# A change to a kernel

A Trainium2 kernel in Tile. Each change is traced through the code before it is run; then its result is given, and at the end why.

## The inputs

From the reference program:

~~~python
D_MODEL = 1024
BATCH = 1
SEQ = 128
DEPTH = 2
DEC_BATCH = 1
DEC_SEQ = 512
PAST_LEN = 128
GRID_W = 64
HEAD_DIM = 64
N_EVEN = (DEPTH + 1) // 2
N_ODD = DEPTH // 2
H_A = 8
Q_RANK = 256
KV_RANK = 128
NOPE_A = 64
ROPE_A = 32
V_A = 64
QK_A = NOPE_A + ROPE_A
H_B = 8
NA_ROWS = 8
NA_COLS = 16
H_C = 8
KV_C = 2
H_D = 8
KV_D = 2
SWA_HALF = 128
QBLOCK = 128
ROPE_THETA = 10000.0
EPS = 1e-6
NEG_INF = -1e30
EVEN_SPLITS = (Q_RANK, KV_RANK, ROPE_A, H_A * V_A, H_B * HEAD_DIM, H_B * HEAD_DIM, H_B * HEAD_DIM, H_B * HEAD_DIM)
EVEN_IN = sum(EVEN_SPLITS)
EVEN_MIX = H_A * V_A + H_B * HEAD_DIM
ODD_SPLITS = (H_C * HEAD_DIM, KV_C * HEAD_DIM, KV_C * HEAD_DIM, H_C * HEAD_DIM, H_D * HEAD_DIM, KV_D * HEAD_DIM, KV_D * HEAD_DIM, H_D * HEAD_DIM)
ODD_IN = sum(ODD_SPLITS)
ODD_MIX = H_C * HEAD_DIM + H_D * HEAD_DIM
kernel_name = 'hybrid_diffusion_prefix_trunk_step'
~~~

## The kernel

This version passes the check below. Parts that the changes do not touch are left out, as marked.

~~~python
from contextlib import ExitStack
import numpy as np
import concourse.bass as bass
import concourse.tile as tile
from concourse import mybir
from concourse._compat import with_exitstack
F32 = mybir.dt.float32
F32R = mybir.dt.float32r
AF = mybir.ActivationFunctionType
OP = mybir.AluOpType
AX = mybir.AxisListType
PSUM = bass.MemoryType.PSUM
DRAM = bass.MemoryType.DRAM
D = 1024
EPS = 1e-6
BIG = 1e30
BB = (2900, 2950, 2600, 2950)
EFILL = 3750
BUDA = 1150
CF0, CF1 = 6000, 3250
BUDC0, BUDC1 = 2000, 1900
BUDD0, BUDD = 950, 1100
NGD = 2
NW, NRAW = 9, 4
C_G, C_B, C_NAQ, C_NAK, C_MQ, C_MK, N_COLS = 0, 16, 64, 65, 66, 67, 68
R_QA, R_KVA, R_NAK, R_MQ, R_MK = 0, 256, 384, 512, 576
R_GQ, R_GK, R_SQ, R_SK, R_SINK, N_ROWS = 640, 768, 896, 1024, 1152, 1160
@with_exitstack
def trunk_kernel(ctx: ExitStack, tc: tile.TileContext, a: dict):
    nc = tc.nc
    V, S, G, T = nc.vector, nc.scalar, nc.gpsimd, nc.tensor
    dma = nc.sync.dma_start
    def pool(name, side="left", bufs=1, space=None):
        kw = dict(name=name, bufs=bufs, reuse_waits="tile")
        if space is not None:
            kw["space"] = space
        else:
            kw["side"] = side
        return tc.alloc_tile_pool(**kw)
    psum = pool("psum", space=PSUM)
    def ps_s():
        return psum.tile([128, 2, 512], F32, tag="S", name="ps_s", bufs=2)
    def ps_t():
        return psum.tile([128, 512], F32, tag="T", name="ps_t", bufs=4)
    def f32(ap):
        return ap.bitcast(F32)
    const = pool("const")
    wp = pool("wp")
    ident = const.tile([128, 128], F32, name="ident")
    cols = const.tile([128, N_COLS], F32, name="cols")
    cT = const.tile([128, 8, 2], F32, name="cT")
    sc = const.tile([128, 8, 32], F32, name="sc")
    bs1 = const.tile([128, 16], F32, name="bs1")
    modS = const.tile([128, 2, 8, 2], F32, name="modS")
    modB = const.tile([128, 2, 8, 2], F32, name="modB")
    modG = const.tile([128, 2, 8, 2], F32, name="modG")
    gcol = const.tile([128, 4], F32, name="gcol")
    S.preload_act_table_set("natural_log_exp_and_others")
    dma(out=cT, in_=a["cT"])
    dma(out=cols, in_=a["cols"])
    dma(out=ident, in_=a["ident"])
    V.memset(sc, 0.0)
    ce = const.tile([128, 8, 2], F32, name="ce")
    S.activation(out=ce, in_=cT, func=AF.Exp, scale=-1.0)
    V.tensor_scalar(out=ce, in0=ce, scalar1=1.0, scalar2=None, op0=OP.add)
    V.reciprocal(out=ce, in_=ce)
    V.tensor_tensor(out=sc[:, :, 0:2], in0=cT, in1=ce, op=OP.mult)
    for l in range(2):
        V.tensor_scalar(out=bs1[:, 8 * l:8 * l + 8], in0=cols[:, C_B + 24 * l + 8:C_B + 24 * l + 16],
                        scalar1=1.0, scalar2=None, op0=OP.add)
    V.tensor_scalar(out=gcol[:, 0:1], in0=cols[:, C_NAQ:C_NAQ + 1], scalar1=-(64 ** -0.5), scalar2=None, op0=OP.mult)
    V.tensor_scalar(out=gcol[:, 1:2], in0=cols[:, C_NAK:C_NAK + 1], scalar1=1.0, scalar2=None, op0=OP.mult)
    V.tensor_scalar(out=gcol[:, 2:3], in0=cols[:, C_MQ:C_MQ + 1], scalar1=-(96 ** -0.5), scalar2=None, op0=OP.mult)
    V.tensor_scalar(out=gcol[:, 3:4], in0=cols[:, C_MK:C_MK + 1], scalar1=1.0, scalar2=None, op0=OP.mult)
    epsc = const.tile([128, 1], F32, name="epsc")
    V.memset(epsc, EPS)
    def rstd(p, ss, n, d, nm, bias=None):
        w = p.tile([128, n], F32, tag="rw" + nm, name="rw", bufs=2)
        y = p.tile([128, n], F32, tag="ry" + nm, name="ry", bufs=2)
        t = p.tile([128, n], F32, tag="rt" + nm, name="rt", bufs=2)
        S.activation(out=y, in_=ss, func=AF.Ln, scale=1.0 / d, bias=epsc if bias is None else bias)
# ... lines 82 to 92 left out
        V.scalar_tensor_tensor(out=y, in0=t, scalar=1.5, in1=y, op0=OP.add, op1=OP.mult)
        return y
    def seg(src, off, n, nseg=1, stride=0):
        X = src.shape[1]
        def f(k):
            return bass.AP(tensor=src.tensor, offset=src.offset + k * 128 * X + off,
                           ap=[[X, 128], [stride, nseg], [1, n]])
        return f
# ... lines 101 to 114 left out
    EARLY = (range(4, 8), range(4))
    LATE = (range(4), range(4, 8))
    def wo_pieces(l):
        return [("WO%d%d" % (l, hf), k) for ks in (EARLY[l], LATE[l]) for hf in range(2) for k in ks]
# ... lines 119 to 122 left out
    def load_raw():
        i = st["load"]
        if i >= len(pieces):
            return
        st["load"] += 1
        c, k = pieces[i]
        f, ns, n = chunks[c]
        if NRAW <= i < 8:
            t = yBt.rearrange("p a n -> p (a n)")[:, 512 * (i - NRAW):512 * (i - NRAW) + 512]
        else:
            t = wp.tile([128, 512], F32, tag="raw", name="raw", bufs=NRAW)
        hold["raw"] = dma(out=t[:, 0:ns * n].rearrange("p (s n) -> p s n", s=ns), in_=f(k)).ins
        raws[i] = t
    hold = {}
    def split_w(dst_hi, dst_lo, src, i):
        S.activation(out=dst_hi, in_=src, func=AF.Copy)
        (V if i % 2 else G).tensor_tensor(out=dst_lo, in0=src, in1=f32(dst_hi), op=OP.subtract)
    def after(key, f):
        with tc.issue_after(hold[key]):
            f()
    wextra = []
    def wtile():
        if wextra:
            p, nm, left = wextra[0]
            wextra[0] = (p, nm, left - 1)
            if left == 1:
                wextra.pop(0)
            return p.tile([128, 2, 512], F32R, name="%s%d" % (nm, left))
        return wp.tile([128, 2, 512], F32R, tag="W", name="W", bufs=NW)
# ... lines 152 to 167 left out
    PASS = ((0, 0), (0, 1), (1, 0))
    def wmod_load(p, l, c0s, n, bufs):
        t = p.tile([128, 8, len(c0s) * n], F32, tag="wm", name="wm", bufs=bufs)
        src = a["w_mod"]
        for i, c0 in enumerate(c0s):
            hold["wm"] = dma(out=t[:, :, i * n:(i + 1) * n],
                in_=bass.AP(tensor=src.tensor, offset=src.offset + l * D * 3 * D + c0,
                            ap=[[3 * D, 128], [128 * 3 * D, 8], [1, n]])).ins
        return t
    def matvec(wm, n, out, ps):
        for r in range(2):
            for g in range(4):
                T.matmul(ps[32 * g:32 * g + 32, 0:n], lhsT=sc[:, 4 * r + g, :], rhs=wm[:, 4 * r + g, 0:n],
                         start=(r == 0), stop=(r == 1))
        S.activation(out=out, in_=ps[:, 0:n], func=AF.Copy)
    def mod_cols(p, ms, ps):
        for u in range(2):
            T.transpose(ps[:, 128 * u:128 * u + 128], ms[:, 128 * u:128 * u + 128], ident)
        mc = p.tile([128, 2, 2], F32, tag="mc", name="mc", bufs=2)
        V.tensor_reduce(out=mc, in_=ps[:, 0:256].rearrange("p (u g v) -> p u v g", u=2, g=4)[:, :, 0:2], axis=AX.X, op=OP.add)
        return mc
    def mod_T(l, j, p, ms, ps):
        mc = mod_cols(p, ms, ps)
        V.tensor_scalar(out=modS[:, l, j, :], in0=mc[:, 0], scalar1=bs1[:, 8 * l + j:8 * l + j + 1],
                        scalar2=cols[:, C_G + 8 * l + j:C_G + 8 * l + j + 1], op0=OP.add, op1=OP.mult)
        V.tensor_scalar(out=modB[:, l, j, :], in0=mc[:, 1], scalar1=cols[:, C_B + 24 * l + j:C_B + 24 * l + j + 1],
                        scalar2=None, op0=OP.add)
    def mod_G(l, i, p, ms, ps):
        mc = mod_cols(p, ms, ps)
        for u in range(2):
            j = 2 * i + u
            V.tensor_scalar(out=modG[:, l, j, :], in0=mc[:, u],
                            scalar1=cols[:, C_B + 24 * l + 16 + j:C_B + 24 * l + 17 + j], scalar2=None, op0=OP.add)
    def gate_rows(l, p, which, tag=None):
        gb = p.tile([128, 1024], F32, tag=tag or "gb%d" % which, name="gb%d" % which, bufs=1)
        for h in range(2):
            ps = ps_t()
            for i in range(4):
                T.transpose(ps[:, 128 * i:128 * i + 128], modG[:, l, 4 * h + i, which:which + 1].to_broadcast([128, 128]),
                            ident)
            copy_ps(gb[:, 512 * h:512 * h + 512], ps)
        return gb
    def xrow(x, t, perm):
        if t == 4:
            return a["x_prompt"]
        src = a["x_sample"]
        if perm:
            return bass.AP(tensor=src.tensor, offset=src.offset + 16 * t * D, ap=[[D, 16], [64 * D, 8], [1, D]])
        return src[128 * t:128 * t + 128, :]
    def norm_rows(p, x):
        j = yBt.rearrange("p a n -> p (a n)")[:, 1536:2560]
        ss = p.tile([128, 1], F32, tag="nss", name="nss", bufs=2)
        S.activation(out=j, in_=x, func=AF.Square, accum_out=ss)
        r = rstd(p, ss, 1, D, "n")
        V.tensor_scalar(out=x, in0=x, scalar1=r, scalar2=None, op0=OP.mult)
    def h_evac(hT, l, j, n0, n, ps, p, v, mix=False):
        sc_, sh_ = modS[:, l, j, v:v + 1], modB[:, l, j, v:v + 1]
        hi, lo = hT[:, j, 0, n0:n0 + n], hT[:, j, 1, n0:n0 + n]
        hold["h"] = S.activation(out=hi, in_=ps, func=AF.Identity, scale=sc_, bias=sh_).ins
        t = p.tile([128, n], F32, tag="h32_%d" % n, name="h32", bufs=2)
        if mix and j % 2:
            S.activation(out=t, in_=ps, func=AF.Identity, scale=sc_, bias=sh_)
        else:
            V.tensor_scalar(out=t, in0=ps, scalar1=sc_, scalar2=sh_, op0=OP.mult, op1=OP.add)
        (V if mix and j % 2 or l == 0 and j == 7 else G).tensor_tensor(out=lo, in0=t, in1=f32(hi), op=OP.subtract)
    def tok_units(hT, t, c, c0, c1, post, last):
        box = {}
        def unit(k0):
            def f():
                if k0 == 0:
                    box["ps"] = ps_t()
                ps = box["ps"]
                for k in (k0, k0 + 1):
                    for i, (x, y) in enumerate(PASS):
                        T.matmul(ps[:, 0:c1 - c0], lhsT=hT[:, k, x, 128 * t:128 * t + 128],
                                 rhs=W[c, k][:, y, c0:c1], start=(k == 0 and i == 0), stop=(k == 7 and i == 2))
                if last:
# ... lines 245 to 250 left out
    def gate_units(hT, c, c0, dst, p, last, bufs=2):
        box = {}
        def unit(hf, k0):
            def f():
                if hf == 0 and k0 == 0:
                    box["g"] = dst()
                if k0 == 0:
                    box["ps"] = ps_t()
                ps, g = box["ps"], box["g"]
                for k in (k0, k0 + 1):
                    for i, (x, y) in enumerate(PASS):
                        T.matmul(ps[:, 0:320], lhsT=W[c, k][:, x, c0:c0 + 128],
                                 rhs=hT[:, k, y, 320 * hf:320 * hf + 320],
                                 start=(k == 0 and i == 0), stop=(k == 7 and i == 2))
                if last and hf == 1:
                    conv()
                    conv()
                if k0 == 6:
                    gs = g[:, 320 * hf:320 * hf + 320]
                    e = p.tile([128, 320], F32, tag="ge", name="ge", bufs=bufs)
# ... lines 271 to 279 left out
    def fill(ns):
        credit[0] += ns
        while len(filler) > rest[0] and credit[0] > 0:
            c, f = filler.pop(0)
            f()
            credit[0] -= c
    def drain():
        rest[0] = 0
        fill(1e9)
        credit[0] = 0.0
    def emit(units):
        for _, f in units:
            f()
    evn = [0]
    def copy_ps(out, in_):
        evn[0] += 1
        if evn[0] % 2:
            V.tensor_copy(out, in_)
        else:
            S.activation(out=out, in_=in_, func=AF.Copy)
    def softmax_fin(P, den, n, w):
        V.reciprocal(out=den, in_=den)
        G.tensor_tensor(out=P, in0=P, in1=den[:, :, None].to_broadcast([128, n, w]), op=OP.mult)
    def gate_mul(y, o, g, perm):
        if perm:
            V.tensor_tensor(out=y.rearrange("p (r c) -> p c r", r=8), in0=o.rearrange("p (c r) -> p c r", r=8),
                            in1=g.rearrange("p (c r) -> p c r", r=8), op=OP.mult)
        else:
            V.tensor_tensor(out=y, in0=o, in1=g, op=OP.mult)
    BANDS = ((0, 3, 0, 768), (0, 4, 3, 256), (2, 6, 8, 384), (3, 6, 12, 0))
    def band_pair(p, Q, KH, KL, Vt, nb, sink, y, g, perm, budget, mid=None, late=False, pre=None):
        Ps, PT = {}, {}
        rden = p.tile([128, 4, 128], F32, tag="rden", name="rden", bufs=1) if late else None
        for e in range(2):
            PT[e] = p.tile([128, 15, 128], F32, tag="PT", name="PT", bufs=2)
        def scores(j):
# ... lines 316 to 322 left out
            for e in range(2):
                T.matmul(s[:, e, 0:w], lhsT=Q[e][:, qs], rhs=KH[e][:, 128 * b0:128 * b1], start=True, stop=False)
            for e in range(2):
                T.matmul(s[:, e, 0:w], lhsT=Q[e][:, qs], rhs=KL[e][:, 128 * b0:128 * b1], start=False, stop=True)
            P = p.tile([128, 2, 512], F32, tag="P", name="P", bufs=3)
            m = p.tile([128, 2], F32, tag="m", name="m", bufs=4)
            den = p.tile([128, 2], F32, tag="den", name="den", bufs=4)
# ... lines 330 to 345 left out
            if sink is not None:
                es = p.tile([128, 2], F32, tag="es", name="es", bufs=4)
# ... lines 348 to 363 left out
        def transp(j):
            P, w = Ps.pop(j)
            if j == 4:
                ps = ps_t()
                for e in range(2):
                    T.transpose(ps[:, 128 * e:128 * e + 128], P[:, e, 0:128], ident)
                pt = p.tile([128, 256], F32, tag="PTp", name="PTp", bufs=1)
                copy_ps(pt, ps[:, 0:256])
                return pt
            for e in range(2):
                ps = ps_t()
                for b in range(w // 128):
                    T.transpose(ps[:, 128 * b:128 * b + 128], P[:, e, 128 * b:128 * b + 128], ident)
                i0 = BANDS[j][2]
                copy_ps(PT[e].rearrange("p b q -> p (b q)")[:, 128 * i0:128 * i0 + w], ps[:, 0:w])
        def prompt_out(pt):
            ps = ps_t()
            for e in range(2):
                T.matmul(ps[64 * e:64 * e + 64, 0:128], lhsT=Vt("p", e), rhs=pt[:, 128 * e:128 * e + 128],
                         start=True, stop=True)
            V.tensor_tensor(out=y(512, 640), in0=ps[:, 0:128], in1=g[:, 512:640], op=OP.mult)
        def norm_gate():
            ps = ps_t()
            for j in range(4):
                T.transpose(ps[:, 128 * j:128 * j + 128], rden[:, j], ident)
            V.tensor_tensor(out=g[:, 0:512], in0=ps, in1=g[:, 0:512], op=OP.mult)
        def out():
            o = ps_t()
            parts = (("c", 0, 2, 0), ("c", 11, 2, 256), (0, 1, 2, 0), (1, 2, 3, 0), (2, 6, 3, 128), (3, 10, 2, 256))
            for i, (kc, i0, nj, q0) in enumerate(parts):
                for e in range(2):
                    T.matmul(o[64 * e:64 * e + 64, q0:q0 + 128 * nj], lhsT=Vt(kc, e),
                             rhs=PT[e][:, i0:i0 + 3 * (nj - 1) + 1:3, :], start=(i == 0), stop=(i == len(parts) - 1),
                             skip_group_check=True)
            gate_mul(y(0, 512), o, g[:, 0:512], perm)
        scores(4)
# ... lines 400 to 423 left out
    class Full:
        def __init__(self, p, npair, prep, score, Vt, y, gates, g0, perm, budget, tail=None):
            self.__dict__.update(locals())
            self.P, self.PT, self.Pp = {}, {}, {}
        def gate(self, i):
            return self.gates[self.g0 + i]
        def s_step(self, h, t):
# ... lines 431 to 433 left out
            P = p.tile([128, 640], F32, tag="P", name="P", bufs=4)
            m = p.tile([128, 1], F32, tag="m", name="m", bufs=4)
            den = p.tile([128, 1], F32, tag="den", name="den", bufs=4)
# ... lines 437 to 442 left out
        def p_step(self, i):
# ... lines 444 to 447 left out
            P = p.tile([128, 2, 128], F32, tag="Pp", name="Pp", bufs=1)
            m = p.tile([128, 2], F32, tag="mp", name="mp", bufs=2)
            den = p.tile([128, 2], F32, tag="denp", name="denp", bufs=2)
# ... lines 451 to 456 left out
        def t_step(self, h, t):
            p = self.p
            if t == 0:
                self.PT[h] = p.tile([128, 5, 512], F32, tag="PT", name="PT", bufs=2)
            PT = self.PT[h]
            P = self.P[h, t]
            ps = ps_t()
            for b in range(4):
                T.transpose(ps[:, 128 * b:128 * b + 128], P[:, 128 * b:128 * b + 128], ident)
            copy_ps(PT[:, 0:4, 128 * t:128 * t + 128], ps.rearrange("p (b q) -> p b q", b=4))
            if t % 2:
                ps = ps_t()
                for u in range(2):
                    T.transpose(ps[:, 128 * u:128 * u + 128], self.P.pop((h, t - 1 + u))[:, 512:640], ident)
                copy_ps(PT[:, 4, 128 * (t - 1):128 * (t + 1)], ps[:, 0:256])
        def pt_step(self, i):
            p = self.p
            P = self.Pp.pop(i)
            ps = ps_t()
            for e in range(2):
                T.transpose(ps[:, 128 * e:128 * e + 128], P[:, e, :], ident)
            pt = p.tile([128, 256], F32, tag="PTp", name="PTp", bufs=1)
            copy_ps(pt, ps[:, 0:256])
            ps = ps_t()
            for e in range(2):
                T.matmul(ps[64 * e:64 * e + 64, 0:128], lhsT=self.Vt(4, 2 * i + e), rhs=pt[:, 128 * e:128 * e + 128],
                         start=True, stop=True)
            V.tensor_tensor(out=self.y[i][:, 512:640], in0=ps[:, 0:128], in1=self.gate(i)[:, 512:640], op=OP.mult)
        def out(self, i):
            o = ps_t()
            for kc in range(5):
                for e in range(2):
                    T.matmul(o[64 * e:64 * e + 64, :], lhsT=self.Vt(kc if kc < 4 else 5, 2 * i + e),
                             rhs=self.PT[2 * i + e][:, kc, :], start=(kc == 0), stop=(kc == 4))
            gate_mul(self.y[i][:, 0:512], o, self.gate(i)[:, 0:512], self.perm)
        def run(self):
# ... lines 493 to 495 left out
            LAG = 2
# ... lines 497 to 519 left out
    def hi_lo(p, hi, lo, src, gain=None):
        if gain is None:
            S.activation(out=hi, in_=src, func=AF.Copy)
            V.tensor_tensor(out=lo, in0=src, in1=f32(hi), op=OP.subtract)
        else:
            S.activation(out=hi, in_=src, func=AF.Copy, scale=gain)
            V.scalar_tensor_tensor(out=lo, in0=src, scalar=gain, in1=f32(hi), op0=OP.mult, op1=OP.subtract)
    def acopy(out, in_, gain=None):
        if gain is None:
            S.activation(out=out, in_=in_, func=AF.Copy)
        else:
            S.activation(out=out, in_=in_, func=AF.Copy, scale=gain)
    def lo_of(out, src, hi, gain=None):
        if gain is None:
            V.tensor_tensor(out=out, in0=src, in1=f32(hi), op=OP.subtract)
        else:
            V.scalar_tensor_tensor(out=out, in0=src, scalar=gain, in1=f32(hi), op0=OP.mult, op1=OP.subtract)
    def q_stack(Q, e, ps, c0, c1, gain):
        a0, a1 = 64 * e, 64 * e + 64
        b0, b1 = 64 - 64 * e, 128 - 64 * e
        gn = None if gain is None else gain[a0:a1]
        acopy(Q[a0:a1, c0:c1], ps[a0:a1], gn)
        lo_of(Q[b0:b1, c0:c1], ps[a0:a1], Q[a0:a1, c0:c1], gn)
    def k_dup(K, e, dst, src, gain=None):
        a0, a1 = 64 * e, 64 * e + 64
        gn = None if gain is None else gain[a0:a1]
        for h0 in (0, 64):
            acopy(dst(K[h0:h0 + 64]), src[a0:a1], gn)
    def transposes(ps, srcs):
        for i, s in enumerate(srcs):
            w = s.shape[1]
            T.transpose(ps[0:w, 128 * i:128 * i + 128], s, ident)
    y0 = pool("y0", side="right")
    yBp = pool("yB", side="right")
    hp = pool("hT0", side="right")
    hT = hp.tile([128, 8, 2, 640], F32R, name="hT")
    yAt = y0.tile([128, 4, 640], F32, name="yAt")
    yBt = yBp.tile([128, 4, 640], F32, name="yBt")
    upraw = yAt.rearrange("p a n -> p (a n)")
    yA = [yAt[:, i, :] for i in range(4)]
    yB = [yBt[:, i, :] for i in range(4)]
    gA = []
    gB = []
    def new_gB():
        gB.append(bp.tile([128, 640], F32, tag="gB", name="gB", bufs=2))
        return gB[-1]
    def new_gA():
        gA.append(ga.tile([128, 640], F32, tag="gA", name="gA", bufs=4))
        return gA[-1]
    sp = pool("start")
    wms = {}
    def start_load(q):
        wms[q] = wmod_load(sp, 0, (1024 + 256 * q, 256 * q), 256, 4)
    xs = []
    for t in range(5):
        x = sp.tile([128, 1024], F32, name="x%d" % t)
        nc.scalar.dma_start(out=x, in_=xrow(None, t, True))
        xs.append(x)
    for t in range(5):
        norm_rows(sp, xs[t])
    for q in range(4):
        start_load(q)
        load_raw()
        load_raw()
    def start_mod(q):
        ps, pc = ps_t(), ps_t()
        ms = sp.tile([128, 512], F32, tag="ms", name="ms", bufs=2)
        matvec(wms.pop(q), 512, ms, ps)
        for u in range(4):
            T.transpose(pc[:, 128 * u:128 * u + 128], ms[:, 128 * u:128 * u + 128], ident)
        mc = sp.tile([128, 4, 2], F32, tag="mc", name="mc", bufs=2)
        V.tensor_reduce(out=mc, in_=pc.rearrange("p (u g v) -> p u v g", u=4, g=4)[:, :, 0:2], axis=AX.X, op=OP.add)
        for i in range(2):
            j = 2 * q + i
            V.tensor_scalar(out=modS[:, 0, j, :], in0=mc[:, i], scalar1=bs1[:, j:j + 1],
                            scalar2=cols[:, C_G + j:C_G + j + 1], op0=OP.add, op1=OP.mult)
            V.tensor_scalar(out=modB[:, 0, j, :], in0=mc[:, 2 + i], scalar1=cols[:, C_B + j:C_B + j + 1],
                            scalar2=None, op0=OP.add)
    def start_h(j):
        pa, pb = ps_t(), ps_t()
        for t in range(4):
            T.transpose(pa[:, 128 * t:128 * t + 128], xs[t][:, 128 * j:128 * j + 128], ident)
        T.transpose(pb[:, 0:128], xs[4][:, 128 * j:128 * j + 128], ident)
        h_evac(hT, 0, j, 0, 512, pa, sp, 0)
        h_evac(hT, 0, j, 512, 128, pb[:, 0:128], sp, 1)
    acc = [ps_s(), ps_s(), ps_t()]
    accs = [acc[0][:, 0], acc[0][:, 1], acc[1][:, 0], acc[1][:, 1], acc[2]]
    def start_proj(j):
        for i, (x, y) in enumerate(PASS):
            for t in range(5):
                T.matmul(accs[t][:, 0:384], lhsT=hT[:, j, x, 128 * t:128 * t + 128], rhs=W["BP0", j][:, y, 0:384],
                         start=(j == 0 and i == 0), stop=(j == 7 and i == 2), skip_group_check=True)
    def start_proj_last():
        for t in range(5):
            for i, (x, y) in enumerate(PASS):
                T.matmul(accs[t][:, 0:384], lhsT=hT[:, 7, x, 128 * t:128 * t + 128], rhs=W["BP0", 7][:, y, 0:384],
                         start=False, stop=(i == 2), skip_group_check=True)
    for j in range(8):
        if j % 2 == 0:
# ... lines 619 to 624 left out
    for _ in range(NW - 8):
        conv()
    sp.release()
    e0p = pool("e0p", side="right")
    bp = pool("bp")
    naK = bp.tile([128, 2, 4, 128], F32, name="naK")
    naV = bp.tile([128, 512], F32, name="naV")
    maskB = bp.tile([128, 896], F32, name="maskB")
    nakrow = bp.tile([128, 128], F32, name="nakrow")
    rows = a["rows"]
    KLB = [bp.tile([128, 896], F32R, name="KLB%d" % e) for e in range(2)]
    for e in range(2):
        G.memset(f32(KLB[e])[64 - 64 * e:128 - 64 * e, :], 0.0)
    def brow(t, r0, n):
        dma(out=t, in_=bass.AP(tensor=rows.tensor, offset=rows.offset + r0, ap=[[0, 128], [1, n]]))
# ... lines 640 to 642 left out
    dma(out=naV, in_=a["nav"])
    dma(out=maskB, in_=a["maskB"])
    brow(nakrow, R_NAK, 128)
    qk, vv = {}, {}
    def b_new(p):
        qk[p] = bp.tile([128, 5, 256], F32, tag="qk", name="qk", bufs=1)
        vv[p] = bp.tile([128, 5, 128], F32, tag="vv", name="vv", bufs=2)
    def b_cache(p):
        kn = bp.tile([128, 128], F32, tag="kn", name="kn", bufs=1)
        hold["kn"] = G.tensor_tensor(out=kn, in0=qk[p][:, 4, 128:256], in1=nakrow, op=OP.mult).ins
        dma(out=a["new_na_k"][2 * p:2 * p + 2].rearrange("h t d -> t h d"),
            in_=kn.rearrange("t (h d) -> t h d", h=2))
        hold["nav"] = dma(out=a["new_na_v"][2 * p:2 * p + 2].rearrange("h t d -> t h d"),
                          in_=vv[p][:, 4, :].rearrange("t (h d) -> t h d", h=2)).ins
    def b_post(p):
        def f(t, ps):
            S.activation(out=vv[p][:, t, :], in_=ps[:, 256:384], func=AF.Copy)
            q = qk[p][:, t, :]
            V.tensor_copy(q, ps[:, 0:256])
            sq = bp.tile([128, 256], F32, tag="sq", name="sq", bufs=2)
            S.activation(out=sq, in_=q, func=AF.Square)
            ss = bp.tile([128, 4], F32, tag="ss", name="ss", bufs=2)
# ... lines 665 to 671 left out
    def b_prep(p):
        gq, gk = gcol[:, 0:1], gcol[:, 1:2]
        Q, KH = [], []
        for e in range(2):
            Q.append(bp.tile([128, 640], F32R, tag="Q", name="Q", bufs=2))
            KH.append(bp.tile([128, 896], F32R, tag="KH", name="KH", bufs=2))
        pq, pk = ps_t(), ps_t()
        transposes(pq, [qk[p][:, t, 0:128] for t in range(4)])
        transposes(pk, [qk[p][:, t, 128:256] for t in range(4)])
        for e in range(2):
            q_stack(Q[e], e, pq, 0, 512, gq)
        for e in range(2):
            h0, h1 = 64 * e, 64 * e + 64
            k_dup(KH[e], e, lambda z: z[:, 128:640], pk, gk)
            lo_of(KLB[e][h0:h1, 128:640], pk[h0:h1], KH[e][h0:h1, 128:640], gk[h0:h1])
        pp = ps_t()
        transposes(pp, [qk[p][:, 4, 0:128], qk[p][:, 4, 128:256]])
        for e in range(2):
# ... lines 690 to 697 left out
    def b_bias(p):
        nb = []
        for e in range(2):
            r = bp.tile([128, 384], F32, tag="rpb", name="rpb", bufs=2)
            dma(out=r, in_=a["rpbT"][2 * p + e])
            t = bp.tile([128, 1152], F32, tag="nb", name="nb", bufs=2)
# ... lines 704 to 710 left out
    erow = e0p.tile([128, 384], F32, name="erow")
    kr = e0p.tile([128, 6, 32], F32, name="kr")
    lats = {}
    def e0_post(t, ps):
        j = bp.tile([128, 256], F32, tag="sq", name="sq", bufs=2)
        ss = e0p.tile([128, 2], F32, tag="ess2", name="ess2", bufs=2)
        S.activation(out=j, in_=ps[:, 0:256], func=AF.Square, scale=1.0 / 16, accum_out=ss[:, 0:1])
        S.activation(out=j[:, 0:128], in_=ps[:, 256:384], func=AF.Square, scale=128 ** -0.5, accum_out=ss[:, 1:2])
        S.activation(out=kr[:, t, :], in_=ps[:, 384:416], func=AF.Copy)
        r = rstd(e0p, ss, 2, 1, "l")
        l = e0p.tile([128, 384], F32, tag="lat", name="lat", bufs=5)
        V.scalar_tensor_tensor(out=l[:, 0:256], in0=ps[:, 0:256], scalar=r[:, 0:1], in1=erow[:, 0:256],
                               op0=OP.mult, op1=OP.mult)
        V.scalar_tensor_tensor(out=l[:, 256:384], in0=ps[:, 256:384], scalar=r[:, 1:2], in1=erow[:, 256:384],
                               op0=OP.mult, op1=OP.mult)
# ... lines 726 to 730 left out
    sq0 = bp.tile([128, 5, 256], F32, tag="PT", name="sq0", bufs=2)
    ss0 = bp.tile([128, 20], F32, name="ss0")
    groups = ((acc[0][:, :, 0:384], 0, 2), (acc[1][:, :, 0:384], 2, 2), (acc[2][:, None, 0:384], 4, 1))
    for z, t0, n in groups:
        S.activation(out=sq0[:, t0:t0 + n], in_=z[:, :, 0:256], func=AF.Square)
        V.tensor_reduce(out=ss0[:, 4 * t0:4 * (t0 + n)], in_=sq0[:, t0:t0 + n].rearrange("p t (h d) -> p (t h) d", d=64),
                        axis=AX.X, op=OP.add)
    for z, t0, n in groups:
        S.activation(out=vv[0][:, t0:t0 + n], in_=z[:, :, 256:384], func=AF.Copy)
    r0 = rstd(bp, ss0, 20, 64, "b0")
    hold0 = hold["act"]
# ... lines 742 to 749 left out
        dma(out=kr[:, 5, :], in_=a["krope_c"])
        dma(out=upraw[:, 0:1024], in_=a["w_kv_up"])
        for k in range(2):
            dma(out=upraw[:, 1024 + 768 * k:1792 + 768 * k], in_=a["w_q_up"][128 * k:128 * k + 128, :])
    for p in range(4):
        if p == 0:
            u = gate_units(hT, "BP%d" % p, 384, new_gB, bp, True)
            with tc.issue_after(holdn):
                emit(u[:-4])
# ... lines 759 to 766 left out
        if p > 0:
            emit(gate_units(hT, "BP%d" % p, 384, new_gB, bp, True))
        if p < 3:
            b_new(p + 1)
            for t in range(5):
                filler.extend(tok_units(hT, t, "BP%d" % (p + 1), 0, 384, b_post(p + 1), False))
        else:
            for t in range(5):
                filler.extend(tok_units(hT, t, "E0", 0, 416, e0_post, t == 4))
        def Vt(kc, e, p=p):
            if kc == "c":
                return naV[:, 128 * p + 64 * e:128 * p + 64 * e + 64]
            return vv[p][:, 4 if kc == "p" else kc, 64 * e:64 * e + 64]
        band_pair(bp, *prep, Vt, nb, None, lambda c0, c1, p=p: yB[p][:, c0:c1], gB[p], True, BB[p])
        drain()
    bp.release()
    ga = pool("ga")
    at = pool("at")
    Aq = at.tile([128, 5, 8, 96], F32, name="Aq")
    Ak = at.tile([128, 6, 8, 96], F32, name="Ak")
    Av = at.tile([128, 6, 8, 64], F32, name="Av")
    ep = pool("ep")
    wq = ep.tile([128, 2, 2, 768], F32R, name="wq")
    wkv = ep.tile([128, 2, 1024], F32R, name="wkv")
    ropeE = ep.tile([128, 2, 5, 32], F32, name="ropeE")
    tabs = ep.tile([128, 4, 5, 32], F32, name="tabs")
    krow = ep.tile([128, 128], F32, name="krow")
    ckT = ep.tile([128, 128], F32, name="ckT")
    ck2 = ep.tile([128, 2, 128], F32R, name="ck2")
    dma(out=ropeE, in_=a["ropeE"])
    brow(krow, R_MQ, 128)
    dma(out=ckT, in_=a["ckvT"])
# ... lines 799 to 805 left out
    krs = ep.tile([128, 6], F32, name="krs")
    def e_rope_k(t):
        j = ep.tile([128, 32], F32, tag="kj", name="kj", bufs=2)
        S.activation(out=j, in_=kr[:, t, :], func=AF.Square, accum_out=krs[:, t:t + 1])
        V.tensor_scalar(out=krs[:, t:t + 1], in0=krs[:, t:t + 1], scalar1=1.0 / 96, scalar2=EPS, op0=OP.mult, op1=OP.add)
        rot = ep.tile([128, 32], F32, tag="rot", name="rot", bufs=2)
        tt = min(t, 4)
        V.tensor_tensor(out=rot, in0=kr[:, t, :], in1=tabs[:, 2, tt, :], op=OP.mult)
        if t < 4:
            m2 = ep.tile([128, 32], F32, tag="m2", name="m2", bufs=2)
# ... lines 816 to 819 left out
    def e_kv(t, lhs):
        ps = ps_s()
# ... lines 822 to 827 left out
        V.tensor_copy(Ak[:, t, :, 0:64], pv[:, :, 0:64])
        S.activation(out=Av[:, t], in_=pv[:, :, 64:128], func=AF.Copy)
        sq = ep.tile([128, 8, 96], F32, tag="esq", name="esq", bufs=1)
        S.activation(out=sq[:, :, 0:64], in_=pv[:, :, 0:64], func=AF.Square)
        ss = ep.tile([128, 8], F32, tag="ess", name="ess", bufs=2)
        V.tensor_reduce(out=ss, in_=sq[:, :, 0:64], axis=AX.X, op=OP.add)
# ... lines 834 to 838 left out
    def e_q(t, LT):
        ps = ps_s()
# ... lines 841 to 847 left out
        sq = ep.tile([128, 8, 96], F32, tag="esq", name="esq", bufs=1)
        pq = ps[:, :, 0:384]
        S.activation(out=sq.rearrange("p (u h) d -> p u (h d)", u=2), in_=pq, func=AF.Square)
        S.activation(out=Aq[:, t].rearrange("p (u h) d -> p u (h d)", u=2), in_=pq, func=AF.Copy)
        ss = ep.tile([128, 8], F32, tag="ess", name="ess", bufs=2)
        V.tensor_reduce(out=ss, in_=sq, axis=AX.X, op=OP.add)
        r = rstd(ep, ss, 8, 96, "q")
        V.tensor_tensor(out=Aq[:, t], in0=Aq[:, t], in1=r[:, :, None].to_broadcast([128, 8, 96]), op=OP.mult)
# ... lines 856 to 860 left out
        m1 = ep.tile([128, 8, 32], F32, tag="qm1", name="qm1", bufs=1)
        m2 = ep.tile([128, 8, 32], F32, tag="qm2", name="qm2", bufs=1)
# ... lines 863 to 866 left out
        V.tensor_tensor(out=x, in0=m1, in1=m2, op=OP.add)
    def e_up(t):
        l = lats.pop(t)
        ps = ps_t()
        transposes(ps, [l[:, 128 * i:128 * i + 128] for i in range(3)])
        LT = ep.tile([128, 2, 384], F32R, tag="LT", name="LT", bufs=1)
        hi_lo(ep, LT[:, 0, :], LT[:, 1, :], ps[:, 0:384])
        e_q(t, LT)
        e_kv(t, lambda x: LT[:, x, 256:384])
    for i in range(3):
        filler.extend(gate_units(hT, "GA", 128 * i, new_gA, ep, False, 1))
    e_kv(5, lambda x: ck2[:, x, :])
    for t in range(5):
        e_up(t)
        fill(EFILL)
    drain()
    tail = gate_units(hT, "GA", 384, new_gA, ep, False, 1)
    after("mm", lambda: emit(tail))
    after("act", lambda: [conv() for _ in range(8)])
# ... lines 886 to 890 left out
    parts = [partd.tile([640, 1024], F32, name="part%d" % l) for l in range(2)]
    def split_y(p, yt, src, t, i):
        r = S.activation(out=yt[:, :, 0, :], in_=src[:, :, 128 * t:128 * t + 128], func=AF.Copy).ins
        (V if i % 2 else G).tensor_tensor(out=yt[:, :, 1, :], in0=src[:, :, 128 * t:128 * t + 128],
                                          in1=f32(yt[:, :, 0, :]), op=OP.subtract)
        return r
    def part_units(l, src, p, gates, xin):
        out = []
        def split(t):
            yts[l, t] = p.tile([128, 4, 2, 128], F32R, tag="ytp", name="ytp", bufs=1)
            split_y(p, yts[l, t], src, t, t + l)
        for t in range(5):
            for hf in range(2):
                box = {}
                def unit(u, t=t, hf=hf, box=box):
                    def f():
                        rows_, cs = slice(128 * t, 128 * t + 128), slice(512 * hf, 512 * hf + 512)
                        if u == 0:
                            if hf == 0 and (l, t) not in yts:
                                split(t)
                            box["x"] = p.tile([128, 512], F32, tag="xb", name="xb", bufs=1)
                            dma(out=box["x"], in_=xin(t)[:, cs])
                            box["ps"] = ps_t()
                        ps = box["ps"]
                        for i in (2 * u, 2 * u + 1):
# ... lines 916 to 921 left out
                        if u == 1:
                            c = p.tile([128, 512], F32, tag="part", name="part", bufs=2)
# ... lines 924 to 932 left out
    def mod_units(p, l, what):
        out = []
        for i in range(4 if what == "gate" else 8):
            box = {}
            def ld(i=i, box=box):
                if what == "gate":
                    box["wm"] = wmod_load(p, l, (2048 + 256 * i,), 256, 2)
                else:
                    box["wm"] = wmod_load(p, l, (1024 + 128 * i, 128 * i), 128, 2)
            def mv(i=i, box=box):
                box["ms"] = p.tile([128, 256], F32, tag="ms", name="ms", bufs=2)
                matvec(box["wm"], 256, box["ms"], ps_t())
            def tr(i=i, box=box):
                (mod_G if what == "gate" else mod_T)(l, i, p, box["ms"], ps_t())
            out.append((ld, mv, tr))
        return out
# ... lines 949 to 952 left out
        def f(i=i, mv=mv):
            mv()
            if i + 2 < len(mods):
                mods[i + 2][0]()
        filler += [(1000, f), (250, tr)]
    AK = {}
    gmq, gmk = gcol[:, 2:3], gcol[:, 3:4]
    def a_prep(h):
        H = ap.tile([96, 11 * 128], F32R, tag="AH", name="AH", bufs=2)
        L = ap.tile([96, 11 * 128], F32R, tag="AL", name="AL", bufs=2)
        p1, p2 = ps_t(), ps_t()
        transposes(p1, [Ak[:, t, h, :] for t in range(4)])
        hi_lo(ap, H[:, 0:512], L[:, 0:512], p1[0:96], gmk[0:96])
        transposes(p2, [Aq[:, t, h, :] for t in range(4)])
        hi_lo(ap, H[:, 768:1280], L[:, 768:1280], p2[0:96], gmq[0:96])
        p3 = ps_t()
        transposes(p3, [Ak[:, 5, h, :], Ak[:, 4, h, :], Aq[:, 4, h, :]])
        hi_lo(ap, H[:, 512:768], L[:, 512:768], p3[0:96, 0:256], gmk[0:96])
        hi_lo(ap, H[:, 1280:1408], L[:, 1280:1408], p3[0:96, 256:384], gmq[0:96])
        AK[h] = (H, L)
    def a_score(h, t, s):
        t_ = AK[h]
        if t == 4:
            for i, (x, y) in enumerate(PASS):
                T.matmul(s, lhsT=t_[x][:, 1280:1408], rhs=t_[y][:, 640:768], start=(i == 0), stop=(i == 2))
            return
        for i, (x, y) in enumerate(PASS):
            for u in range(2):
                T.matmul(s[:, u, 0:320], lhsT=t_[x][:, 768 + 128 * t:896 + 128 * t], rhs=t_[y][:, 320 * u:320 * u + 320],
                         start=(i == 0), stop=(i == 2))
    gA_rows = {}
    def gate_unit(v):
        def f():
            gA_rows[v] = gate_rows(0, ap, v, "gb")
        return (900, f)
    pu = part_units(0, yBt, ap, gA_rows, lambda t: xrow(None, t, False))
    pu = [gate_unit(0)] + pu[:16] + [gate_unit(1)] + pu[16:]
    mix = filler[8:]
# ... lines 991 to 994 left out
    while mix or pu:
        filler.extend(mix[:1] + pu[:1] + mix[1:2] + pu[1:2])
        del mix[:2], pu[:2]
    Full(ap, 4, a_prep, a_score, lambda kc, h: Av[:, kc, h, :], yA, gA, 0, True, BUDA).run()
    drain()
    def out_proj(l, src, p, gbs, start, half, done):
        ysp, xres = {}, {}
        def split(t):
            ysp[t] = p.tile([128, 4, 2, 128], F32R, tag="yt", name="yt", bufs=2 if l else 3)
            split_y(p, ysp[t], src, t, 1)
        def load(t):
            q = ldp if l or t % 2 == 0 else p
            xres[t] = q.tile([128, 1024], F32, tag="xres", name="xres", bufs=5 if l else 1)
            dma(out=xres[t], in_=parts[l][128 * t:128 * t + 128, :])
# ... lines 1009 to 1018 left out
        for t in range(5):
# ... lines 1020 to 1025 left out
            for hf in range(2):
                ps = ps_t()
                for i, k in enumerate(LATE[l]):
                    for j, (u, v) in enumerate(PASS):
# ... lines 1030 to 1032 left out
                tmp = p.tile([128, 512], F32, tag="otmp", name="otmp", bufs=2 if l else 1)
# ... lines 1034 to 1044 left out
    hT1 = hp.tile([128, 8, 2, 640], F32R, name="hT1")
    x1d = pool("x1d", space=DRAM)
    x1 = x1d.tile([640, 1024], F32, name="x1")
# ... lines 1048 to 1050 left out
    ropeO = cp1.tile([128, 2, 5, 64], F32, name="ropeO")
    orow = cp1.tile([128, 520], F32, name="orow")
    nsink = cp1.tile([128, 8], F32, name="nsink")
    qscale = cp1.tile([128, 1], F32, name="qscale")
    kvC = cp1.tile([128, 5, 256], F32, name="kvC")
    V.memset(qscale, -(64 ** -0.5))
    gC, gD = [], []
    def new_g(lst):
        def f():
            lst.append(cp.tile([128, 640], F32, tag="g", name="g", bufs=4))
            return lst[-1]
        return f
    otabs = {}
    def tables(i, eng=G):
        t = cp1.tile([128, 2, 5, 64], F32, tag="tab%d" % (i % 2), name="tab", bufs=1)
        for u in range(2):
            r0 = 128 * i + 64 * u
            eng.tensor_tensor(out=t[:, u], in0=ropeO[:, u], in1=orow[:, None, r0:r0 + 64].to_broadcast([128, 5, 64]),
                            op=OP.mult)
        otabs[i] = t
    def rope_o(m1, m2, x, n, t, tab):
        def tb(u, c0, c1):
            return tab[:, u, t, None, c0:c1].to_broadcast([128, n, c1 - c0])
        V.tensor_tensor(out=m1, in0=x, in1=tb(0, 0, 64), op=OP.mult)
        if t < 4:
            for i in range(2):
                V.tensor_tensor(out=m2[:, :, 32 * i:32 * i + 32], in0=x[:, :, 32 - 32 * i:64 - 32 * i],
                                in1=tb(1, 32 * i, 32 * i + 32), op=OP.mult)
    def norm_rope(t, ps, parts):
        n = sum(x[0] for x in parts)
        sq = cp1.tile([128, 6, 64], F32, tag="sq", name="sq", bufs=1)
        m1 = cp1.tile([128, 6, 64], F32, tag="m1", name="m1", bufs=1)
        m2 = cp1.tile([128, 6, 64], F32, tag="m2", name="m2", bufs=1)
        S.activation(out=sq[:, 0:n], in_=heads(ps[:, 0:64 * n]), func=AF.Square)
# ... lines 1085 to 1088 left out
        ss = cp1.tile([128, 8], F32, tag="ss", name="ss", bufs=2)
        V.tensor_reduce(out=ss[:, 0:n], in_=sq[:, 0:n], axis=AX.X, op=OP.add)
# ... lines 1091 to 1094 left out
        for k, _, dst in parts:
# ... lines 1096 to 1098 left out
    def new_qt(p, bufs):
        return p.tile([128, 5, 256], F32, tag="qt", name="qt", bufs=bufs)
    def heads(z):
        return z.rearrange("p (h d) -> p h d", d=64)
    def kv_out(kv, kname, vname):
        for nm, c0 in ((kname, 0), (vname, 128)):
            dma(out=a[nm].rearrange("h t d -> t h d"), in_=heads(kv[:, 4, c0:c0 + 128]))
    def cpost(qdst, kv, gq, gk, names):
        def f(t, ps):
            acopy(kv[:, t, 128:256], ps[:, 384:512])
            norm_rope(t, ps, ((4, otabs[gq], heads(qdst[:, t, :])), (2, otabs[gk], heads(kv[:, t, 0:128]))))
            if t == 4:
                kv_out(kv, *names)
        return f
    def dpost(dsts):
        def f(t, ps):
            for i, d in enumerate(dsts):
                norm_rope(t, ps[:, 256 * i:256 * i + 256], ((4, otabs[2], heads(d[:, t, :])),))
        return f
    def q_prep(src, i):
        Q = [cp.tile([128, 640], F32R, tag="Q", name="Q", bufs=4) for _ in range(2)]
        pq, pp = ps_t(), ps_t()
        transposes(pq, [src[:, t, 128 * i:128 * i + 128] for t in range(4)])
        transposes(pp, [src[:, 4, 128 * i:128 * i + 128]])
        for e in range(2):
            q_stack(Q[e], e, pq, 0, 512, qscale)
            q_stack(Q[e], e, pp[:, 0:128], 512, 640, qscale)
        return Q
    def k_prep(kv, ctx_k, front):
        KH = [cp.tile([128, 896], F32R, tag="KH", name="KH", bufs=2) for _ in range(2)]
        KL = [cp.tile([128, 896], F32R, tag="KL", name="KL", bufs=2) for _ in range(2)]
# ... lines 1130 to 1143 left out
    def l1_start():
        dma(out=ropeO, in_=a["ropeO"])
        brow(orow, R_GQ, 520)
    def l1_half(t, hf, x):
        if hf == 0:
            xns[t] = (op.tile([128, 1024], F32, tag="xn", name="xn", bufs=3),
                      op.tile([128, 2], F32, tag="nss2", name="nss2", bufs=2))
        cs = slice(512 * hf, 512 * hf + 512)
        r = S.activation(out=xns[t][0][:, cs], in_=x[:, cs], func=AF.Square, accum_out=xns[t][1][:, hf:hf + 1])
        if (t, hf) == (0, 1):
            hold["sq"] = r.ins
            after("sq", lambda: [conv(1) for _ in range(3)])
    def l1_norm(t, x):
        dma(out=x1[128 * t:128 * t + 128, :], in_=x)
        xn, ss2 = xns.pop(t)
        ss = op.tile([128, 1], F32, tag="nss", name="nss", bufs=2)
        V.tensor_tensor(out=ss, in0=ss2[:, 0:1], in1=ss2[:, 1:2], op=OP.add)
# ... lines 1161 to 1167 left out
            def rows_():
                V.tensor_scalar(out=nsink, in0=orow[:, 512:520], scalar1=-1.0, scalar2=None, op0=OP.mult)
                for i in range(2):
                    tables(i, V)
            after("xn", rows_)
        pend.append((t, xn))
    def l1_h():
        t, xn = pend.pop(0)
        v = int(t == 4)
        for q in range(2):
            ps = ps_t()
            for i in range(4):
                j = 4 * q + i
                T.transpose(ps[:, 128 * i:128 * i + 128], xn[:, 128 * j:128 * j + 128], ident)
            for i in range(4):
                h_evac(hT1, 1, 4 * q + i, 128 * t, 128, ps[:, 128 * i:128 * i + 128], op, v, True)
    pend = []
    def l1_c1(t):
        emit(tok_units(hT1, t, "C1", 0, 512, cpost(qc[0], kvC, 0, 1, ("new_gqa_k", "new_gqa_v")), False))
    def l1_done(t, x):
        l1_norm(t, x)
        if len(pend) > 2:
            l1_h()
        if t > 2:
            l1_c1(t - 3)
# ... lines 1193 to 1203 left out
    ctxk = cp.tile([128, 2, 128], F32, name="ctxk")
    ctxv = cp.tile([128, 2, 128], F32, name="ctxv")
    kvD = cp.tile([128, 5, 256], F32, name="kvD")
    dma(out=ctxk[:, 0, :], in_=a["gkT"])
    dma(out=ctxk[:, 1, :], in_=a["skT"])
    dma(out=ctxv[:, 0, :], in_=a["gv"])
    dma(out=ctxv[:, 1, :], in_=a["sv"])
# ... lines 1211 to 1222 left out
    def c_score(h, t, s):
        kvh, q = h // 4, Qc[h]
        qs = slice(128 * t, 128 * t + 128)
        if t == 4:
            T.matmul(s, lhsT=q[:, qs], rhs=KHc[kvh][:, 768:896], start=True, stop=False)
            T.matmul(s, lhsT=q[:, qs], rhs=KLc[kvh][:, 768:896], start=False, stop=True)
            return
        for u in range(2):
            T.matmul(s[:, u, 0:320], lhsT=q[:, qs], rhs=KHc[kvh][:, 128 + 320 * u:448 + 320 * u], start=True, stop=False)
        for u in range(2):
            T.matmul(s[:, u, 0:320], lhsT=q[:, qs], rhs=KLc[kvh][:, 128 + 320 * u:448 + 320 * u], start=False, stop=True)
    def Vc(kc, h):
        c0 = 64 * (h // 4)
        if kc == 5:
            return ctxv[:, 0, c0:c0 + 64]
        return kvC[:, kc, 128 + c0:192 + c0]
    def c_half(i, budget, tail):
        def prep(h):
            if h % 2 == 0 and 4 * i + h not in Qc:
                Qc[4 * i + h], Qc[4 * i + h + 1] = q_prep(qc[i], h // 2)
        Full(c2, 2, prep, lambda h, t, s: c_score(4 * i + h, t, s), lambda kc, h: Vc(kc, 4 * i + h),
             [yCt[:, 2 * i + j, :] for j in range(2)], gC, 2 * i, False, budget, tail).run()
# ... lines 1245 to 1257 left out
    dma(out=maskD, in_=a["maskD"])
# ... lines 1259 to 1264 left out
    def d_start():
        drain()
        hp.release()
        wx2 = pool("wx2")
        y1d = pool("y1d")
        dp = pool("dp")
        wextra.append((wx2, "Wd", 3))
        yd.extend((y1d.tile([128, 4, 640], F32, name="yDt"), dp, y1d, wx2))
        gD_rows.extend(gate_rows(1, y1d, v) for v in range(2))
        for _ in range(3):
            conv()
        filler.extend(part_units(1, yCt, dp, gD_rows, lambda t: x1[128 * t:128 * t + 128, :]))
    for p in range(4):
        rest[0] = 2 if p == 3 else 0
        def Vt(kc, e, p=p):
            c0 = 64 * (p // 2)
            if kc == "c":
                return ctxv[:, 1, c0:c0 + 64]
            return kvD[:, 4 if kc == "p" else kc, 128 + c0:192 + c0]
        def mid(p=p):
            if p < 3:
                nxt.append(q_prep(qd[(p + 1) // 2], (p + 1) % 2))
# ... lines 1287 to 1297 left out
    def l1_out(t, hf, x):
        cs = slice(512 * hf, 512 * hf + 512)
        dma(out=a["y_prompt"][:, cs] if t == 4 else a["y_sample"][128 * t:128 * t + 128, cs], in_=x[:, cs])
# ... lines 1301 to 1303 left out
_OUTS = [("y_prompt", (128, 1024)), ("y_sample", (512, 1024)), ("new_mla_ckv", (128, 128)), ("new_mla_krope", (128, 32)),
         ("new_na_k", (8, 128, 64)), ("new_na_v", (8, 128, 64)), ("new_gqa_k", (2, 128, 64)), ("new_gqa_v", (2, 128, 64)),
         ("new_swa_k", (2, 128, 64)), ("new_swa_v", (2, 128, 64))]
_SHAPES = [(1, 128, 1024), (1, 512, 1024), (1, 1, 128, 128), (1, 1, 128, 32), (1, 1, 8, 128, 64), (1, 1, 8, 128, 64),
           (1, 1, 2, 128, 64), (1, 1, 2, 128, 64), (1, 1, 2, 128, 64), (1, 1, 2, 128, 64)]
def _constants():
    out = {"ident": np.eye(128, dtype=np.float32)}
    def rope(rot, perm):
# ... lines 1312 to 1320 left out
        C = np.concatenate([c, c], -1).reshape(4, 128, rot)
        Z = np.concatenate([-s, s], -1).reshape(4, 128, rot)
# ... lines 1323 to 1341 left out
def kernel(**inputs):
# ... lines 1343 to 1348 left out
    A = _constants()
# ... lines 1350 to 1384 left out
    for name, v in A.items():
        v = ca(v)
        arrays["in_" + name] = v
        args[name] = nc.dram_tensor("in_" + name, v.shape, _mybir.dt.from_np(v.dtype), kind="ExternalInput").ap()
    for name, shape in _OUTS:
        args[name] = nc.dram_tensor("out_" + name, shape, F32, kind="ExternalOutput").ap()
# ... lines 1391 to 1395 left out
~~~

## The check

Each version is built for the chip and then run in the instruction-level simulator with its race detector on. The run must end, and the outputs must be finite and agree with the reference within bounds. A version can fail by a data race, a semaphore race, a deadlock, NaN or inf, wrong values, a read of memory that it has not written, or a refusal by the build. The simulator fills memory that was never written with NaN and refuses most reads of bytes that still belong to an earlier tile. Tile gives a tile its slot at its first write; tiles of one tag take their slots in the order in which the code first writes them, while other ready work may be reordered; a deadlock over slots is found when the kernel is built. The race detector takes semaphore waits and drains, with what follows from them, as order. Queue order serves between TensorE's matmuls and transposes, except in the row-tile case below; on another engine it does not order a compute instruction's write after an earlier compute instruction's read, whatever the distance. It also counts as data races, when nothing orders them, two engines on one PSUM bank and 32-partition quadrant, reads included; two matmuls from different row tiles of one tiling mode into one bank and quadrant; and two Pool instructions in which different Q7 cores both read or both write the same 16 partitions, the cores being counted from each operand's start partition. A wait on an engine's compute instruction covers its earlier compute instructions. Most reads of SBUF or PSUM bytes last written under another tensor's name are refused, padding included.

## Change 1, to the kernel above

~~~diff
--- before.py
+++ after.py
@@ -569,18 +569,48 @@
     sp = pool("start")
     wms = {}
     def start_load(q):
-        wms[q] = wmod_load(sp, 0, (1024 + 256 * q, 256 * q), 256, 4)
+        wms[q] = wmod_load(sp, 0, (1024 + 256 * q, 256 * q), 256, 3)
     xs = []
     for t in range(5):
         x = sp.tile([128, 1024], F32, name="x%d" % t)
-        nc.scalar.dma_start(out=x, in_=xrow(None, t, True))
+        dma(out=x, in_=xrow(None, t, False))
         xs.append(x)
-    for t in range(5):
-        norm_rows(sp, xs[t])
     for q in range(4):
         start_load(q)
         load_raw()
         load_raw()
+    xT = sp.tile([128, 8, 640], F32, name="xT")
+    def x_T(j):
+        return xT[:, j, :]
+    def start_pair(u):
+        for t in (2 * u, 2 * u + 1):
+            norm_rows(sp, xs[t])
+        for q in range(4):
+            ps = ps_t()
+            for i in range(2):
+                for t in range(2):
+                    T.transpose(ps[:, 256 * i + 128 * t:256 * i + 128 * t + 128],
+                                xs[2 * u + t][:, 256 * q + 128 * i:256 * q + 128 * i + 128], ident)
+            for i in range(2):
+                src = ps[:, 256 * i:256 * i + 256].rearrange("p (g n) -> p g n", g=4)
+                dst = x_T(2 * q + i)[:, 0:512].rearrange("p (n g) -> p g n", g=8)[:, 4 * u:4 * u + 4, :]
+                if q % 2:
+                    V.tensor_copy(dst, src)
+                else:
+                    S.activation(out=dst, in_=src, func=AF.Copy)
+    for u in range(2):
+        start_pair(u)
+    norm_rows(sp, xs[4])
+    for q in range(2):
+        ps = ps_t()
+        for i in range(4):
+            T.transpose(ps[:, 128 * i:128 * i + 128], xs[4][:, 512 * q + 128 * i:512 * q + 128 * i + 128], ident)
+        src = ps.rearrange("p (i n) -> p i n", i=4)
+        dst = xT[:, 4 * q:4 * q + 4, 512:640]
+        if q % 2:
+            V.tensor_copy(dst, src)
+        else:
+            S.activation(out=dst, in_=src, func=AF.Copy)
     def start_mod(q):
         ps, pc = ps_t(), ps_t()
         ms = sp.tile([128, 512], F32, tag="ms", name="ms", bufs=2)
@@ -596,12 +626,8 @@
             V.tensor_scalar(out=modB[:, 0, j, :], in0=mc[:, 2 + i], scalar1=cols[:, C_B + j:C_B + j + 1],
                             scalar2=None, op0=OP.add)
     def start_h(j):
-        pa, pb = ps_t(), ps_t()
-        for t in range(4):
-            T.transpose(pa[:, 128 * t:128 * t + 128], xs[t][:, 128 * j:128 * j + 128], ident)
-        T.transpose(pb[:, 0:128], xs[4][:, 128 * j:128 * j + 128], ident)
-        h_evac(hT, 0, j, 0, 512, pa, sp, 0)
-        h_evac(hT, 0, j, 512, 128, pb[:, 0:128], sp, 1)
+        h_evac(hT, 0, j, 0, 512, x_T(j)[:, 0:512], sp, 0)
+        h_evac(hT, 0, j, 512, 128, x_T(j)[:, 512:640], sp, 1)
     acc = [ps_s(), ps_s(), ps_t()]
     accs = [acc[0][:, 0], acc[0][:, 1], acc[1][:, 0], acc[1][:, 1], acc[2]]
     def start_proj(j):
~~~

### Trace

1. The hunks in diff order.
 - `start_load`: tag `wm` goes from 4 to 3 buffers of [128, 8, 512] F32.
 - x loads: moved from the Activation queue to `dma` (SP), with rows now unpermuted.
 - `norm_rows` for all five tiles moves from before the `start_load`/`load_raw` loop to after it. Its scratch is `yBt` columns 1536:2560.
 - New `xT` [128, 8, 640] in `sp`, filled by `start_pair(0)`, `start_pair(1)` and a prompt loop, through ten `ps_t()` tiles of tag T.
 - `start_h`: its PSUM tiles and transposes go. `h_evac` now reads `xT`.

2. Is the column order kept? Before, `xrow(..., True)` put token 64r + 16t + c at partition 8c + r of `xs[t]`, so hT column 8·col + r held token 64r + col. After, `xs[2u+t]` partition m is token 128(2u+t) + m, with r = 4u + 2t + m//64 and col = m%64.
 - The source split `"p (g n) -> p g n", g=4` gives g = 2t + m//64, n = m%64.
 - The destination `"p (n g) -> p g n", g=8` sliced `4 * u:4 * u + 4` puts it at column 8n + 4u + g.
 - First case u=0, g=0, n=0: column 0. Middle u=1, g=1, n=5: column 45, token 64·5+5=325. Last u=1, g=3, n=63: column 511, token 511. All agree.

3. Are the feature chunks right? For q, i the transpose reads features 256q+128i, which is j = 2q+i, the index in `x_T(2 * q + i)`. q=3, i=1 reads 896:1024 for j=7. The prompt loop reads 512q+128i, written to `xT[:, 4 * q:4 * q + 4, 512:640]`; q=1, i=3 is j=7. Every byte of `xT` (8 × 512 plus 8 × 128) is written before `start_h` reads it.

4. Operand legality. The copies read F32 PSUM and write strided F32 SBUF on V or S. Each `ps_t` tile is one 2 KiB bank: four 128-column transposes fill 512 columns, and nothing accumulates. In `h_evac`, S and V now read SBUF, and G's subtract still has SBUF operands only. Legal throughout.

5. Space, in bytes per partition, with small tiles padded to 32.
 - const: 2464. wp: 4·2048 + 9·4096 = 45056. yAt and yBt: 20480. hT: 40960.
 - sp: wm 3·16384 = 49152, xs 20480, xT 20480, ms 4096, h32 4096 + 1024, small tiles about 320, giving 99648.
 - Total 208608. The Trainium skill's SBUF page gives about 208 KiB usable, 212992. About 4.3 KiB remain by the printed tiles, so there is no sign of a refusal.

6. Does dropping `wm` to three buffers close a cycle? Load q=3 needs the slot of q=0, freed by `matvec` in `start_mod(0)`. That matvec first-writes a tag T tile, which comes after the ten new T tiles. Those need the normalised `xs`, whose Square writes `yBt` 1536:2560, also written by a raw load that the code emits after `start_load(3)`. If SP issued strictly in code order, this would be a cycle. But the raw load has no data or slot dependency on `wm` q=3, and other ready work may be reordered past a DMA that has no slot. Nothing printed forces the cycle. It remains a secondary risk.

7. What does the moved scratch overlap? `load_raw` has `if NRAW <= i < 8:` with target `yBt...[:, 512 * (i - NRAW):512 * (i - NRAW) + 512]`, NRAW = 4. The loop calls it twice for each of four q, eight trips:
 - i = 0..3: four `raw` slots.
 - i = 4: columns 0:512. i = 5: 512:1024. i = 6: 1024:1536.
 - i = 7: columns 1536:2048.
 `norm_rows` uses `yBt.rearrange("p a n -> p (a n)")[:, 1536:2560]` as the output of `func=AF.Square`. The overlap is 1536:2048, exactly raw piece 7. The starting value of `st["load"]` is in unseen lines, but the bound `i < 8` and the eight calls match a start at 0.

8. Who wrote and read those bytes before the change? All five Squares were emitted first, then the DMA of piece 7 overwrote the dead scratch, then a later `conv` read it. The old order protected the piece.

9. And now? The DMA of piece 7 is emitted in the q=3 trip. `start_pair(0)` then squares xs[0] and xs[1], `start_pair(1)` squares xs[2] and xs[3], and `norm_rows(sp, xs[4])` squares the prompt, each over columns 1536:2560. Could a `conv` read piece 7 in between? No `conv()` stands between the `load_raw` calls and these norms. The body of `conv` is unseen, but it is the consumer of `raws`, and the first calls can only be in the `for j in range(8)` loop or after it. The loop evidently holds eight, since `for _ in range(NW - 8): conv()` follows.

10. Does this show as a race? Both writes and the later read are under the one tile `yBt`, in ordinary instructions, so Tile's tracking orders DMA, then Squares, then the conv read. Every access is ordered and the bytes are written under the right name. The content alone is wrong: raw piece 7 becomes the squares of prompt features 0..511, finite numbers.

11. What does it feed? The piece list is partly unseen. `start_proj_last` uses `W["BP0", 7]`, and eight BP0 pieces are needed first, so piece 7 is most plausibly that chunk. Its columns 0:384 enter q, k and v of pair 0 for every token, and 384:512 its gate. Weights replaced by values of order 1 spoil `new_na_k`, `new_na_v` and the trunk. Whichever chunk it is, a weight is destroyed.

12. Other moves. The x loads on SP only change queue, and their semaphores still gate the Squares. Removing two PSUM tiles per `start_h` removes waits that guarded only those tiles.

13. Weighing: the lost raw piece is certain on every schedule that completes. The slot cycle of step 6 is possible only if SP were held in code order. No NaN arises, because the squares are finite and later norms stay positive. The forecast is a run that completes cleanly and then fails the comparison with finite wrong values.

Verdict before the run: it gives wrong values (chance of passing: 4 in 100).

### Result

The version produced NaN or inf.

~~~text
NonfiniteError: dt.float32@ps_t_635_set:[[512, 128], [1, 320]]_acted has 8373 nonfinite elements, 20.44189453125%
~~~

## Trying a fix

Steps 7 to 9 name the fault: the Squares destroy raw piece 7. Likely it feeds `gate_units`, whose `[1, 320]` PSUM slice then overflows an exponential: 8373 of 128·320 = 40960 is 20.44 per cent. The repair needs 1024 scratch columns off pieces 4 to 7; `yAt` is idle.

~~~diff
--- before.py
+++ after.py
@@ -216,5 +216,5 @@
         return src[128 * t:128 * t + 128, :]
     def norm_rows(p, x):
-        j = yBt.rearrange("p a n -> p (a n)")[:, 1536:2560]
+        j = yAt.rearrange("p a n -> p (a n)")[:, 0:1024]
         ss = p.tile([128, 1], F32, tag="nss", name="nss", bufs=2)
         S.activation(out=j, in_=x, func=AF.Square, accum_out=ss)
~~~

Raw pieces 4 to 7 keep `yBt` columns 0:2048 to themselves, so the weights survive the late norms. The first printed use of `yAt` is the later load of `w_kv_up` into `upraw`, which Tile orders after the Squares. No tile or byte is added, and the 208608-byte total stands. The remaining risk is an earlier use of `yAt` in a left-out line, or a second fault in the new `xT` path; the recounted column order makes that unlikely. Chance of passing: 90 in 100.

The patched version passed the check.

The pass confirms that taking the Squares' junk output off `yBt` removes the overwrite; the patched version was not run on a chip. It cures the fault and keeps the late norms, the three `wm` buffers and the `xT` path. The run does not prove the exponential overflow, a guess at a left-out line marked "Likely". The order of the weight pieces is left out too, so it is inferred that piece 7 is the chunk which feeds that gate. In exchange, the later load into `upraw` must follow the Squares. No hunk was tested alone.

## Why change 1 failed

Every access to the shared columns of `yBt` is ordered, so no race is reported. The rule comes from the code: one tile region serves two uses, and only program order separates them. In the kernel before the change all Squares were emitted before any raw load, so the scratch was dead when piece 7 arrived. A chip would be harmed too, since Tile's semaphores would enforce the same destructive order.

The trace in hindsight. Steps 7 to 10 reached the overwrite correctly. Step 13 went wrong: "No NaN arises, because the squares are finite". It assumed that finite weights give finite intermediates, and checked only the norms. Step 11 had already said that columns 384:512 enter the gate, yet no step followed them. The printed `ps[:, 0:320]` product and the tile tagged `ge` pointed to a nonlinear gate. The opening lines show one way in which this kernel forms a sigmoid: `func=AF.Exp, scale=-1.0`, add one, reciprocal. The Trainium skill's page on ScalarE activation LUTs says that exp overflows far positive. So inf was a live outcome, though its certainty depended on input sizes that are not printed.

Step 6 left a slot cycle open. The failing version was built and ran as far as the nonfinite values, so no such cycle was found. The patched version keeps three `wm` buffers, and its Squares no longer share bytes with piece 7, so the link that step 6 feared is absent there.

To carry over. When loads or norms are reordered, compare the column ranges of any scratch output with data parked in the same tile. Then follow the corrupted data through any exponential before choosing between wrong values and inf.
